# A change to a kernel

A Trainium2 kernel in raw Bass. Each change is traced through the code before it is run; then its result is given, and at the end why.

## The inputs

From the reference program:

~~~python
D_MODEL = 1024
BATCH = 1
SEQ = 512
DEPTH = 2
HEAD_DIM = 64
N_MEM = 256
MEM_HEADS = 4
MEM_WIDTH = MEM_HEADS * HEAD_DIM
RWKV_HEADS = 12
RWKV_WIDTH = RWKV_HEADS * HEAD_DIM
DECAY_LORA = 64
AAA_LORA = 64
GATE_LORA = 128
SHIFT_WIDTH = 3 * RWKV_WIDTH + DECAY_LORA + AAA_LORA + GATE_LORA
A_IN_WIDTH = SHIFT_WIDTH + MEM_WIDTH
A_OUT_WIDTH = RWKV_WIDTH + MEM_WIDTH
DIL_GROUPS = ((128, 1), (512, 4), (2048, 16))
DIL_HEADS_PER_GROUP = 4
DIL_HEADS = DIL_HEADS_PER_GROUP * len(DIL_GROUPS)
DIL_WIDTH = DIL_HEADS * HEAD_DIM
DIL_BLOCK = 128
B_IN_WIDTH = DIL_WIDTH + MEM_WIDTH
B_OUT_WIDTH = DIL_HEADS_PER_GROUP * HEAD_DIM + MEM_WIDTH
D_FF = 2816
CONV_WIDTH = 3
ROPE_THETA = 10000.0
RMS_EPS = 1e-6
LNX_EPS = 64e-5
NEG_INF = -1e30
N_A = DEPTH // 2
N_B = DEPTH - N_A
kernel_name = "yoco_rwkv7_dilated_memory_convffn"
~~~

The reference program's inputs, by name, type and shape:

~~~text
x: float32 [1, 512, 1024]
mem: float32 [1, 256, 1024]
attn_norm: float32 [2, 1024]
a_w_in: float32 [1, 1024, 2816]
a_mu: float32 [1, 2560]
a_w0: float32 [1, 768]
a_w2: float32 [1, 64, 768]
a_a0: float32 [1, 768]
a_a2: float32 [1, 64, 768]
a_g2: float32 [1, 128, 768]
a_k_k: float32 [1, 768]
a_k_a: float32 [1, 768]
a_r_k: float32 [1, 12, 64]
a_lnx_w: float32 [1, 768]
a_lnx_b: float32 [1, 768]
a_w_out: float32 [1, 1024, 1024]
kv_norm: float32 [1024]
kv_w: float32 [1024, 1536]
kv_k_norm: float32 [64]
b_w_in: float32 [1, 1024, 1024]
b_q_norm: float32 [1, 64]
b_w_out: float32 [1, 512, 1024]
mem_norm: float32 [2, 1024]
mem_w_kv: float32 [2, 1024, 512]
mem_q_norm: float32 [2, 64]
mem_k_norm: float32 [2, 64]
ffn_norm: float32 [2, 1024]
ffn_w_up: float32 [2, 1024, 5632]
ffn_conv_w: float32 [2, 3, 5632]
ffn_conv_b: float32 [2, 5632]
ffn_w_down: float32 [2, 2816, 1024]
~~~

## The kernel

This version passes the check below. Parts that the changes do not touch are left out, as marked.

~~~python
from contextlib import ExitStack
import numpy as np
import concourse.bass as bass
from concourse import mybir
F32 = mybir.dt.float32
F32R = mybir.dt.float32r
ALU = mybir.AluOpType
ACT = mybir.ActivationFunctionType
AX = mybir.AxisListType
P = 128
HP = P // 2
T = 512
D = 1024
KD = D // P
HD = 64
NMEM = 256
MEMH = 4
PAIRS = 6
CHUNK = 64
NCH = T // CHUNK
CP = NCH // 2
# ... lines 22 to 25 left out
RES = 4
SLOTS = 4
SLOTW = FT // 2 * P
TILEW = KD * P
LNX_EPS = 64e-5
RMS_EPS = 1e-6
DECAY = -float(np.exp(-0.5))
# ... lines 33 to 46 stand in the diff
G_ATTN0, G_ATTN1, G_KV, G_FFN0, G_FFN1, G_MEM0, G_MEM1 = range(0, 56, 8)
G_KN, G_QN, G_MQ0, G_MQ1, G_MK0, G_MK1, MU_WA, MU_G = range(56, 64)
G_CONV = 64
G_PAIR = G_CONV + 2 * 2 * FT * 4
# ... lines 51 to 57 stand in the diff
def width(n):
    down = any(mlp_tiles(l, f)[1] <= n < mlp_tiles(l, f)[1] + KD for l in range(2) for f in range(2))
    return SLOTW if down else TILEW
# ... lines 61 to 76 left out
def trunk(nc, xT, memT, consts, params, ropes, masks, w_small, w_mem, w_pairs, w_ring, outT):
    ctx = ExitStack()
    with ctx:
        def sb(name, shape):
            return ctx.enter_context(nc.sbuf_tensor(name, shape, F32))
        made = {}
        def sem(name):
            if name not in made:
                made[name] = ctx.enter_context(nc.semaphore(name))
            return made[name]
        y = sb("y", [P, KD, T])
        ring = sb("ring", [P, SLOTS, SLOTW])
        cst = sb("cst", [P, C_END])
        par = sb("par", [P, G_END])
        derived = sb("derived", [P, PAIRS * NPAR + 2])
        rstd = sb("rstd", [P, T])
        mem_k = sb("mem_k", [P, 2, 2, 2, NMEM])
# ... lines 94 to 99 stand in the diff
            x0 = tensor(start, "x0", [P, KD, T])
        with ExitStack() as rwkv_layer:
# ... lines 102 to 107 left out
        w_hi = tensor(ctx, "w_hi", [P, 2, SLOTW], F32R)
        w_lo = tensor(ctx, "w_lo", [P, 2, SLOTW], F32R)
        with ExitStack() as mlp_layer:
            in_hi = tensor(mlp_layer, "in_hi", [P, KD, T], F32R)
# ... lines 112 to 114 left out
            z_lo = tensor(mlp_layer, "z_lo", [P, HALF, T], F32R)
            z_raw = tensor(mlp_layer, "z_raw", [P, 2, T])
# ... lines 117 to 142 stand in the diff
        blk = cst[:, C_BLK:C_BLK + P]
        rot = cst[:, C_ROT:C_ROT + P]
        tri = cst[:, C_TRI:C_TRI + P]
        ident64 = cst[:, C_ID64:C_ID64 + CHUNK]
        head_sel = cst[:, C_SEL:C_SEL + 2]
        reset = cst[:, C_RESET:C_RESET + NCH * PAD]
        rms_eps, lnx_eps = epsb[:, 0:1], epsb[:, 1:2]
        def level(v):
            return cst[:, C_LEV + v * CHUNK:C_LEV + (v + 1) * CHUNK]
        def col(i):
            return par[:, i:i + 1]
# ... lines 154 to 157 left out
        at = [0]
# ... lines 159 to 188 left out
        MT, Rp, S = part(NCH, HD), part(NCH, CHUNK), part(NCH, HD)
# ... lines 190 to 192 left out
        at[0] = rw_late
        hn_a = (part(2, T), part(2, T), part(2, T))
        qm_a = part(2, T)
        memx, memh, mem_rs = part(KD, NMEM), part(KD, NMEM), part(NMEM)
        wmem = part(KD, 2 * MEMH * HD)
        at[0] = rw_late + 8 * T
        qs_a, pm_a, pt_a = part(2, P), part(MEMH, NMEM), part(2, MEMH, T)
        psum = ctx.enter_context(nc.psum_tensor("bank", [P, 8, T], F32))
        bank = [psum[:, i, :] for i in range(8)]
# ... lines 202 to 204 left out
        used = sem("ring_used")
# ... lines 206 to 217 left out
        def by_residue(a):
            return a.rearrange("p (u r) -> p r u", r=RES)
        def step_of(n):
            return n // 2, n % 2, n % 2
        def stats(k, p, b=None):
            at = 16 + 4 * k + 2 * p
# ... lines 224 to 235 stand in the diff
            sp.dma_start(memx, memT).then_inc(sem("mem_in"), 16)
            sp.dma_start(cst[:, :], consts).then_inc(sem("tables_in"), 16)
            sp.dma_start(par[:, :], params).then_inc(sem("tables_in"), 16)
            sp.dma_start(wmem, w_mem[0]).then_inc(sem("wmem_in"), 16)
            sp.dma_start(x0[:, :, :], xT).then_inc(sem("x_in"), 16)
# ... lines 241 to 246 left out
            sp.wait_ge(sem("mv_mm"), 2)
# ... lines 248 to 267 left out
            def stream(n0, n1):
                turns = (n1 - n0) // SLOTS
                if turns > 1:
                    with sp.Fori(0, turns) as i:
                        for b in range(SLOTS):
                            one(SLOTS * i + (n0 + b), n0 + b)
                    n0 += SLOTS * turns
                for n in range(n0, n1):
                    one(n, n)
            def one(n, like):
                if isinstance(n, int) and n < N_SPLIT + SLOTS:
                    sp.wait_ge(used, n - SLOTS + 1)
                else:
                    sp.wait_ge(sem("w_lo"), n - (N_SPLIT + SLOTS - 1))
                ring_tile(n, like % SLOTS, width(like) == SLOTW)
            for n in range(N_SPLIT, N_MLP0):
                one(n, n)
            for half in range(2):
# ... lines 286 to 297 stand in the diff
                stream(up, down)
                stream(down, down + KD)
            for m in range(KD):
                sp.wait_ge(sem("x_up"), 5 * KD + m + 1)
                sp.dma_start(outT[m], x[:, m, :]).then_inc(sem("out"), 16)
            sp.wait_ge(sem("out"), 16 * KD)
        @block.tensor
        def _(pe):
            def mm(out, lhsT, rhs, first=True, last=True):
                return nc.tensor.matmul(out, lhsT, rhs, start=first, stop=last, skip_group_check=True)
            def head_sum(u):
                _, sq, _, n = heads_of(u)
                pe.wait_ge(sem("hn_sqd"), u + 1)
# ... lines 311 to 322 stand in the diff
                        pe.wait_ge(sem(ready[0]), ready[1] + k)
                    ks = slice(base + k * P, base + (k + 1) * P)
# ... lines 325 to 330 stand in the diff
                w = (g if j is None else Q0 + g) % QSLOTS
                pe.wait_ge(sem("q_split"), n + 1)
                for b in range(2):
                    k, ks = 2 * (g % 4) + b, slice(b * P, (b + 1) * P)
                    if j is None and g < 4:
                        pe.wait_ge(sem("h_ready"), k + 1)
# ... lines 337 to 349 left out
                pe.wait_ge(sem("xsq"), k + 1)
                q = mm(bank[7][:, :], ones, y[:, k, :], k == 0, k == KD - 1)
            q.then_inc(sem("x_ss"), 1)
# ... lines 353 to 357 left out
                        pe.wait_ge(sem("hn_sqd"), u - 1)
# ... lines 359 to 377 left out
                pe.wait_ge(sem("hn_sqd"), i + 1)
# ... lines 379 to 656 left out
                pe.wait_ge(sem("w_lo"), n - (N_SPLIT - 1))
# ... lines 658 to 662 left out
                        pe.wait_ge(sem("x_up"), KD * e + m - 1)
                    elif m == KD - 1:
                        pe.wait_ge(sem("x_up"), 1)
# ... lines 666 to 669 left out
            def square_sum(q):
                pe.wait_ge(sem("sq_sum"), (KD - 2) * (q + 1))
                mm(bank[7][:, :], ones, y[:, 0, :], True, False)
                pe.wait_ge(sem("xsq"), KD * (q + 2))
                mm(bank[7][:, :], ones, y[:, KD - 1, :], False, True).then_inc(sem("x_ss"), 1)
            out_product(0, N_OUTA, SLOTS, KD, 0, 1)
            def mlp(l, h_at):
                for half in range(2):
                    up, down = mlp_tiles(l, half)
                    g0 = FT * l + HALF * half
                    def up_pair(p, q):
                        if not isinstance(p, int) or g0 + p >= 2:
                            pe.wait_ge(sem("conv_done"), p + (g0 - 1))
                        for s in range(2):
# ... lines 684 to 686 left out
                            split_product(bank[b][:, :], n, in_hi, in_lo, KD,
                                          ready=("h_ready", h_at + 1) if q == 0 and s == 0 and half == 0 else None)\
# ... lines 689 to 691 left out
                    with pe.Fori(0, 2) as i:
                        for b in range(SLOTS):
                            split_ready(SLOTS * i + (down + b))
                            pe.wait_ge(sem("x_up"), SLOTS * i + (KD * e + b - 1))
                            for k in range(HALF):
# ... lines 697 to 700 left out
                                o = bank[4 + b % 2][:, :]
                                mm(o, w_hi[:, w, ks], z_hi[:, k, :], k == 0, False)
# ... lines 703 to 738 stand in the diff
                r, i, _ = step_of(n)
                rs = slice(r * P, (r + 1) * P)
# ... lines 741 to 749 left out
            def weights(n):
# ... lines 751 to 755 left out
                for b, qs in ((0, range(0, 4)), (0, range(4, 6)), (1, range(4, 6)), (1, range(0, 4))):
                    for q in qs:
                        at = weight_block(b, q)
# ... lines 759 to 762 left out
            def outputs(n):
# ... lines 764 to 768 left out
                for q in range(6):
                    for b in range(2):
                        s = 2 * i + b + (4 * (q - 3) if q >= RES else 0)
                        at = weight_block(b, q)
# ... lines 773 to 791 left out
        def _(act):
            def root(out, in_, count, eps):
                return nc.scalar.activation(out, in_, ACT.Sqrt, bias=eps, scale=1.0 / count)
            def copy(out, in_):
                return nc.scalar.activation(out, in_, ACT.Copy)
            act.wait_ge(sem("mem_in"), 16)
            for k in range(KD):
                nc.scalar.activation(memh[:, k, :], memx[:, k, :], ACT.Square).then_inc(sem("msq"), 1)
            act.wait_ge(sem("x_in"), 16)
            for k in range(KD):
                nc.scalar.activation(y[:, k, :], x0[:, k, :], ACT.Square).then_inc(sem("xsq"), 1)
            act.wait_ge(sem("derived"), 2)
            act.wait_ge(sem("mem_ss"), 1)
            root(mem_rs, bank[6][:, 0:NMEM], D, rms_eps).then_inc(sem("mem_sd"), 1)
            def stream_root(e):
                act.wait_ge(sem("x_ss"), e + 1)
                root(rstd[:, :], bank[7][:, :], D, rms_eps).then_inc(sem("x_sd"), 1)
# ... lines 809 to 839 stand in the diff
                    head_out((U_MK0, U_MK1)[l] + i)
                if l == 0:
                    norm_split(-1, h_hi, y)
                for i in range(2):
                    act.wait_ge(sem("mv_mm"), 2 * l + i + 1)
                    copy(mem_v[:, l, i, :], bank[4 + i][:, 0:NMEM]).then_inc(sem("mv_out"), 1)
# ... lines 846 to 850 left out
            for i, dst in enumerate((kx, rx)):
                act.wait_ge(used, N_LORA + i + 1)
                nc.scalar.activation(dst, bank[4 + i][:, :], ACT.Identity,
                                     scale=derived[:, PAIRS * NPAR + i:PAIRS * NPAR + i + 1]).then_inc(sem("own"), 1)
# ... lines 855 to 1006 left out
            def split(n):
                if n >= N_END:
                    return
                i, w = n % SLOTS, width(n)
                act.wait_ge(landed[i], 16 * (n // SLOTS + 1))
# ... lines 1012 to 1024 stand in the diff
                        split(n)
            act.wait_ge(sem("y_out"), PAIRS)
            split(N_SPLIT)
            for k in range(KD):
                copy(in_hi[:, k, :], y[:, k, :]).then_inc(sem("in_hi"), 1)
# ... lines 1030 to 1034 left out
            def mlp(l):
                for half in range(2):
                    up, down = mlp_tiles(l, half)
                    g0 = FT * l + HALF * half
                    def up_pair(p, q):
                        b = (g0 + q) % 2
                        for s in range(2):
# ... lines 1042 to 1046 left out
                            nc.scalar.activation(conv[:, 2 * b + s, :], bank[2 * b + s][:, :], ACT.Identity,
                                                 scale=tap(l, tile, 2), bias=tap(l, tile, 3)).then_inc(sem("conv_own"), 1)
# ... lines 1049 to 1051 left out
                        copy(z_hi[:, bass.ds(p, 1), :], z_raw[:, b, :].unsqueeze(1)).then_inc(sem("z_hi"), 1)
                    mlp_pairs(act, up_pair)
                    squares(down, 3 * l + 1 + half, 1)
            def split_at(p, n0, q):
                n = n0 + 2 * q
                i, w = n % SLOTS, width(n)
                if isinstance(p, int):
                    return split(n)
                turn = (n0 + 2 * q) // SLOTS + 1
                act.wait_ge(landed[i], 8 * (p - q) + 16 * turn)
                act.wait_ge(used, 2 * p + (n0 - 1))
# ... lines 1063 to 1088 stand in the diff
                if n >= 2:
                    act.wait_ge(sem("da_tr"), 3 * (n - 1))
                for b in range(2):
                    nc.scalar.activation(pr[:, p, b, :], sm[:, p, b, :], ACT.Exp, bias=stats(1, p, b), scale=HD ** -0.5,
                                         accum_out=stats(2, p, b)).then_inc(sem("da_exp"), 1)
            def weights(n):
# ... lines 1095 to 1097 left out
                for b, at in ((0, 0), (1, 8 * P)):
                    act.wait_ge(sem("da_tr"), 3 * n + (1, 3)[b])
                    copy(pT[:, p, at:at + T], bank[(4, 6)[b]][:, :]).then_inc(sem("da_pt"), 1)
# ... lines 1101 to 1114 left out
                copy(in_hi[:, k, :], y[:, k, :]).then_inc(sem("in_hi"), 1)
# ... lines 1116 to 1118 left out
                copy(in_hi[:, k, :], y[:, k, :]).then_inc(sem("in_hi"), 1)
# ... lines 1120 to 1124 left out
        def _(dve):
# ... lines 1126 to 1137 left out
            def scaled(dst, src, gain, by, sig):
                return V.scalar_tensor_tensor(out=dst, in0=src, scalar=gain, in1=by, op0=ALU.mult, op1=ALU.mult)\
                    .then_inc(sem(sig), 1)
            def stream_rstd(e):
                dve.wait_ge(sem("x_sd"), e + 1)
                V.reciprocal(rstd[:, :], rstd[:, :]).then_inc(sem("x_rc"), 1)
                dve.wait_ge(sem("x_rc"), e + 1)
# ... lines 1145 to 1147 left out
                dve.wait_ge(sem("in_hi"), KD + at + k + 1)
                lower(lo[:, k, :], src, hi[:, k, :], sig)
            def norm_split(q, gain, hi, lo, raw, at, x=x):
                for k in range(KD + 1):
                    if 2 <= k < KD:
                        dve.wait_ge(sem("h_ready"), KD * (q + 1) + k - 1)
                    if k < KD:
                        scaled(raw[:, k % 2, :], x[:, k, :], col(gain + k), rstd[:, :], "n_raw")
                    if k:
                        input_low(hi, lo, raw[:, (k - 1) % 2, :], k - 1, at, "h_ready")
            def split(n, like=None):
                if isinstance(n, int) and n >= N_END:
                    return
                like = n if like is None else like
                w = width(like)
                dve.wait_ge(sem("w_hi"), n - (N_SPLIT - 1))
                lower(w_lo[:, like % 2, 0:w], ring[:, like % SLOTS, 0:w], w_hi[:, like % 2, 0:w], "w_lo")
            def head_norm(u, gain):
                raw, _, rs, n = heads_of(u)
                dve.wait_ge(sem("hn_sd"), u + 1)
                V.reciprocal(rs, rs).then_inc(sem("hn_rc"), 1)
                dve.wait_ge(sem("hn_rc"), u + 1)
                if memory_key(u):
                    l, i = u // U_MK1, u % 2
                    for hh in range(2):
                        hs = slice(HD * hh, HD * hh + HD)
                        q = V.scalar_tensor_tensor(out=mem_k[hs, l, i, hh, :], in0=raw[hs], scalar=par[hs, gain:gain + 1],
# ... lines 1175 to 1182 stand in the diff
            norm_split(-1, G_ATTN0, h_hi, h_lo, y, -KD, x0)
            for i in range(2):
                head_norm(i, G_MK0)
# ... lines 1186 to 1188 left out
            def shifted(dst, src, mu, sig):
                V.scalar_tensor_tensor(out=dst[:, 1:T], in0=src[:, 0:T - 1], scalar=mu, in1=dst[:, 1:T],
                                       op0=ALU.mult, op1=ALU.add).then_inc(sem(sig), 1)
# ... lines 1192 to 1348 left out
            def residual(n0, e, slots):
                for m in range(KD):
                    if slots < 1 and m % 2 == 0:
                        dve.wait_ge(sem("out_half"), m // 2 + 1)
                    else:
                        dve.wait_ge(used, n0 + int(slots * (m + 1)))
                    if e:
                        dve.wait_ge(sem("x_up"), KD * (e - 1) + m + 1)
                    elif m == 0:
# ... lines 1358 to 1365 stand in the diff
            split(N_SPLIT + 1)
            residual(N_OUTA, 0, 1)
            stream_rstd(1)
            norm_split(0, G_FFN0, in_hi, in_lo, in_raw, KD)
            def tap(l, tile, k):
                return par[:, bass.ds(4 * tile + (G_CONV + l * 2 * FT * 4 + k), 1)]
            def mlp(l, in_at):
                for half in range(2):
                    up, down = mlp_tiles(l, half)
                    g0 = FT * l + HALF * half
                    def up_pair(p, q):
                        b = (g0 + q) % 2
                        for s in range(2):
                            c = conv[:, 2 * b + s, :]
                            split(2 * p + (up + 2 + s), up + 2 + s + 2 * q)
                            for lag in (1, 2):
# ... lines 1382 to 1385 left out
                                V.scalar_tensor_tensor(out=c[:, lag:T], in0=bank[2 * b + s][:, 0:T - lag],
                                                       scalar=tap(l, 2 * p + (2 * HALF * half + s), 2 - lag), in1=c[:, lag:T],
                                                       op0=ALU.mult, op1=ALU.add)\
                                    .then_inc(sem("conv_one" if lag == 1 else ("conv_gate", "conv_done")[s]), 1)
                        dve.wait_ge(sem("z_hi"), p + (g0 + 1))
                        lower(z_lo[:, bass.ds(p, 1), :], z_raw[:, b, :].unsqueeze(1), z_hi[:, bass.ds(p, 1), :], "z")
# ... lines 1392 to 1419 stand in the diff
                    dve.wait_ge(sem("da_exp"), 2 * (n - 1))
                dve.wait_ge(sem(f"da_sc{b}"), n + 1)
                V.tensor_tensor_reduce(sm[:, p, b, :], psum[:, 2 * b:2 * b + 2, :].rearrange("p b t -> p (b t)")[:, 0:6 * P],
                                       mask[:, r, :], 1.0, -3e38, ALU.add, ALU.max, stats(0, p, b)).then_inc(sem("da_sm"), 1)
            def softmax_bound(n):
                p = n % 2
                dve.wait_ge(sem("da_sm"), 2 * n + 2)
                V.tensor_scalar(stats(1, p), stats(0, p), -HD ** -0.5, None, ALU.mult).then_inc(sem("da_nb"), 1)
# ... lines 1428 to 1452 left out
            dve.wait_ge(sem("w_lo"), N_OUTB + 2 - N_SPLIT)
# ... lines 1454 to 1463 left out
        def _(pool):
            G = nc.gpsimd
            G.memset(mem_k[:, :, :, :, :], 0.0).then_inc(sem("zeroed"), 1)
            def memory_attention(l):
                m = mem_attn[l]
                def token_tile(c, first):
                    g = 4 * l + c
# ... lines 1471 to 1477 stand in the diff
                w = (g if j is None else Q0 + g) % QSLOTS
                if g % 4 == 0:
# ... lines 1480 to 1483 left out
                if j is None:
                    o = g - QSLOTS
                    if o >= 0 and o % 4 == 3:
                        pool.wait_ge(used, o // 4 + 1)
# ... lines 1488 to 1498 left out
                src = ring[:, t, (g % 4) * QW:(g % 4 + 1) * QW]
# ... lines 1500 to 1575 left out
                    pool.wait_ge(sem("xsq"), KD * (q + 1) + m + 1)
                    if m > 1:
                        pool.wait_ge(sem("sq_sum"), (KD - 2) * q + m - 1)
                    G.tensor_tensor(y[:, 0, :], y[:, 0, :], y[:, m, :], ALU.add).then_inc(sem("sq_sum"), 1)
            def mlp(l):
                for half in range(2):
                    g0 = FT * l + HALF * half
                    def up_pair(p, q):
# ... lines 1584 to 1588 left out
                        G.tensor_tensor(z_raw[:, b, :], silu[:, b, :], conv[:, 2 * b + 1, :], ALU.mult).then_inc(sem("z_raw"), 1)
                    mlp_pairs(pool, up_pair)
# ... lines 1591 to 1611 stand in the diff
            mlp(1)
def shape_constants():
    i = np.arange(P)
# ... lines 1615 to 1619 left out
    turn = np.zeros((P, P), np.float32)
# ... lines 1621 to 1637 left out
    rope = np.stack([np.tile(f(ang).T, (4, 1)) for f in (np.cos, np.sin)], axis=1).astype(np.float32)
    tok = np.arange(T).reshape(P, RES).T
    keys = tok.reshape(-1)
    d = i[:, None] - i[None]
    own = [np.where(d >= 0, 0, -1e30), np.where((d >= 0) & (d % 4 == 0), 0, -1e30)]
    masks = []
    for r in range(RES):
# ... lines 1645 to 1650 stand in the diff
    return w.reshape(k // P, P, n // P, P).transpose(2, 1, 0, 3).reshape(n // P, P, k)
def columns(v):
    return v.reshape(-1, P).T
def kernel(**inputs):
# ... lines 1655 to 1658 left out
    cst, rope, masks = shape_constants()
# ... lines 1660 to 1668 left out
    w_ring = np.zeros((N_END, P, SLOTW), f32)
    w_ring[N_LORA:N_LORA + 2, :, 0:TILEW] = w_in[18:20]
    w_ring[N_QM0:N_QM0 + 2, :, 0:TILEW] = w_in[20:22]
    w_ring[N_OUTA:N_OUTA + KD, :, 0:TILEW] = tiles_of(a["a_w_out"][0])
    kv = tiles_of(a["kv_w"])
# ... lines 1674 to 1680 stand in the diff
        u = tiles_of(a["ffn_w_up"][l])
        dn = tiles_of(a["ffn_w_down"][l])
# ... lines 1683 to 1700 left out
    par[:, G_KN] = np.tile(a["kv_k_norm"], 2)
    par[:, G_QN] = np.tile(a["b_q_norm"][0], 2)
# ... lines 1703 to 1720 left out
~~~

## The check

Each version is built for the chip and then run in the instruction-level simulator with its race detector on. The run must end, and the outputs must be finite and agree with the reference within bounds. A version can fail by a data race, a semaphore race, a deadlock, NaN or inf, wrong values, a read of memory that it has not written, or a refusal by the build. The simulator fills memory that was never written with NaN and refuses most reads of bytes that still belong to an earlier tile.

## Change 1, to the kernel above

~~~diff
--- before.py
+++ after.py
@@ -33,14 +33,15 @@
 KRV_BANKS = 2, 3, 2
 NPAR = 10
 MUK, MUR, MUV, PW0, PA0, KKP, KAP, RKP, LNW, LNB = range(NPAR)
-N_LORA, N_QM0, N_OUTA, N_MLP0, N_K, N_V, N_Q, N_QM1, N_OUTB, N_MLP1, N_END = 0, 2, 4, 12, 72, 78, 84, 90, 92, 96, 156
+N_LORA, N_QM0, N_OUTA, N_MLP0, N_QM1, N_Q, N_K, N_V, N_OUTB, N_MLP1, N_END = 0, 2, 4, 12, 72, 74, 80, 86, 92, 96, 156
+QK_TILES = 14
 N_SPLIT = N_OUTA + SLOTS
 QW = TILEW // 4
 QSLOTS = 3
 Q0 = 4 * N_OUTA
 HALF = FT // 2
 UPS = 2 * HALF
-U_MK0, U_QM0, U_MK1, U_K, U_Q, U_QM1, U_END = 0, 2, 4, 6, 12, 18, 20
+U_MK0, U_QM0, U_MK1, U_QM1, U_Q, U_K, U_END = 0, 2, 4, 6, 8, 14, 20
 C_ID, C_ONE, C_BLK, C_ROT, C_TRI, C_ID64, C_SEL, C_LEV = 0, 128, 256, 384, 512, 640, 704, 708
 C_RESET = C_LEV + (LEVELS + 1) * CHUNK
 C_END = C_RESET + NCH * PAD
@@ -51,7 +52,7 @@
 G_END = G_PAIR + PAIRS * NPAR
 ARENA = 26320
 def memory_key(u):
-    return u < U_QM0 or U_MK1 <= u < U_K
+    return u < U_QM0 or U_MK1 <= u < U_QM1
 def mlp_tiles(l, half):
     n = (N_MLP0, N_MLP1)[l] + half * (UPS + KD)
     return n, n + UPS
@@ -94,6 +95,7 @@
         mem_v = sb("mem_v", [P, 2, 2, MEMH * HD])
         stat = sb("stat", [P, 32])
         epsb = sb("epsb", [P, 2])
+        tok = sb("tok", [P, 32])
         def tensor(group, name, shape, dt=F32):
             return group.enter_context(nc.sbuf_tensor(name, shape, dt))
         with ExitStack() as start:
@@ -117,26 +119,24 @@
             conv = tensor(mlp_layer, "conv", [P, 4, T])
             silu = tensor(mlp_layer, "silu", [P, 2, T])
         with ExitStack() as dilated_layer:
+            with ExitStack() as attention:
+                sm = tensor(attention, "sm", [P, 2, 2, 6 * P])
+                pr = tensor(attention, "pr", [P, 2, 2, 6 * P])
+                pT = tensor(attention, "pT", [P, 2, 12 * P])
+            b_hi = tensor(dilated_layer, "b_hi", [P, KD, T], F32R)
+            b_lo = tensor(dilated_layer, "b_lo", [P, KD, T], F32R)
+            rope = tensor(dilated_layer, "rope", [P, 2, T])
+            b_raw = tensor(dilated_layer, "b_raw", [P, 2, T])
+            t1 = tensor(dilated_layer, "t1", [P, 2, T])
+            mask = tensor(dilated_layer, "mask", [P, RES, 6 * P])
+            with ExitStack() as memory:
+                qs_b = tensor(memory, "qs_b", [P, 2, P])
+                pm_b = tensor(memory, "pm_b", [P, MEMH, NMEM])
+                pt_b = tensor(memory, "pt_b", [P, 2, MEMH, T])
             kT = tensor(dilated_layer, "kT", [P, 6, T])
             qT = tensor(dilated_layer, "qT", [P, 6, T])
             vtok = tensor(dilated_layer, "vtok", [P, RES, 6 * P])
             qm_b = tensor(dilated_layer, "qm_b", [P, 2, T])
-            with ExitStack() as projections:
-                rope = tensor(projections, "rope", [P, 2, T])
-                b_hi = tensor(projections, "b_hi", [P, KD, T], F32R)
-                b_lo = tensor(projections, "b_lo", [P, KD, T], F32R)
-                b_raw = tensor(projections, "b_raw", [P, 2, T])
-                hz = tensor(projections, "hz", [P, 2, T])
-                t1 = tensor(projections, "t1", [P, 2, T])
-            with ExitStack() as attention:
-                mask = tensor(attention, "mask", [P, RES, 6 * P])
-                sm = tensor(attention, "sm", [P, 2, 2, 6 * P])
-                pr = tensor(attention, "pr", [P, 2, 2, 6 * P])
-                pT = tensor(attention, "pT", [P, 2, 12 * P])
-            with ExitStack() as memory:
-                qs_b = tensor(memory, "qs_b", [P, 2, P])
-                pm_b = tensor(memory, "pm_b", [P, MEMH, NMEM])
-                pt_b = tensor(memory, "pt_b", [P, 2, MEMH, T])
         cosT, sinT = rope[:, 0, :], rope[:, 1, :]
         ident = cst[:, C_ID:C_ID + P]
         ones = cst[:, C_ONE:C_ONE + P]
@@ -224,12 +224,23 @@
             return stat[:, at:at + 2] if b is None else stat[:, at + b:at + b + 1]
         def weight_block(b, q):
             return ((q if b == 0 else q + 8 if q < RES else q + 2)) * P
+        def heads_of(u):
+            n = NMEM if memory_key(u) else T
+            return hn_a[0][:, u % 2, 0:n], hn_a[1][:, u % 2, 0:n], hn_a[2][:, u % 2, 0:n], n
         def unit(s):
-            return U_K + s if s < 6 else U_K + s - 6
-        def heads_of(u):
-            raw, sq, rs = (hz, y[:, 0:2, :], y[:, 2:4, :]) if u >= U_K else hn_a
-            n = NMEM if memory_key(u) else T
-            return raw[:, u % 2, 0:n], sq[:, u % 2, 0:n], rs[:, u % 2, 0:n], n
+            return U_QM1 + s
+        tok_eps, tok_rstd = tok[:, 0:8], tok[:, 8:16]
+        def tok_stat(u):
+            return tok[:, 16 + 8 * (u % 2):24 + 8 * (u % 2)]
+        def squares_of(u):
+            return y[:, 1 + u % 2, :]
+        sin_part = y[:, 3, :]
+        def tok_wide(u):
+            return y[:, 4 + u % 2, :]
+        def residues(a):
+            return a.rearrange("p (r u) -> p r u", r=RES)
+        def heads_out(u):
+            return qT[:, u - U_Q, :] if u < U_K else kT[:, u - U_K, :]
         block = ctx.enter_context(nc.Block())
         @block.sync
         def _(sp):
@@ -286,12 +297,10 @@
                 up, down = mlp_tiles(0, half)
                 stream(up, down)
                 stream(down, down + KD)
-            stream(N_K, N_K + SLOTS)
+            stream(N_QM1, N_QM1 + SLOTS)
             sp.wait_ge(sem("x_up"), 3 * KD)
             sp.dma_start(rope[:, :, :], ropes).then_inc(sem("rope_in"), 16)
-            stream(N_K + SLOTS, N_MLP1)
-            sp.wait_ge(used, N_OUTB)
-            sp.wait_ge(sem("rope_done"), 12)
+            stream(N_QM1 + SLOTS, N_MLP1)
             sp.dma_start(mask[:, :, :], masks.rearrange("p (r t) -> p r t", t=6 * P)).then_inc(sem("mask_in"), 16)
             for half in range(2):
                 up, down = mlp_tiles(1, half)
@@ -311,12 +320,7 @@
                 if u >= 2:
                     pe.wait_ge(sem("hn_sd"), u - 1)
                 mm(bank[2 + u % 2][:, 0:n], blk, sq).then_inc(sem("hn_ss"), 1)
-            def rope_turn(u):
-                pe.wait_ge(sem("hn_done"), u + 1)
-                if u >= U_K + 2:
-                    pe.wait_ge(sem("rope_done"), u - U_K - 1)
-                mm(bank[4 + u % 2][:, :], rot, hz[:, u % 2, :]).then_inc(sem("rope_mm"), 1)
-            def split_product(out, n, hi, lo, kn, base=0, ready=None, between=lambda k: None):
+            def split_product(out, n, hi, lo, kn, base=0, ready=None, between=lambda k: None, read=None):
                 for k in range(kn):
                     between(k)
                     if ready:
@@ -325,6 +329,8 @@
                     mm(out, w_hi[:, n % 2, ks], hi[:, k, :], k == 0, False)
                     mm(out, w_hi[:, n % 2, ks], lo[:, k, :], False, False)
                     i = mm(out, w_lo[:, n % 2, ks], hi[:, k, :], False, k == kn - 1)
+                    if read and k < kn - 1:
+                        i.then_inc(sem(read), 1)
                 return i
             def quarter(out, j, g, first, last):
                 n = g if j is None else Q0 + 12 * j + g
@@ -703,36 +709,66 @@
                                 mm(o, w_hi[:, w, ks], z_lo[:, k, :], False, False)
                                 q = mm(o, w_lo[:, w, ks], z_hi[:, k, :], False, k == HALF - 1)
                             q.then_inc(used, 1)
-                if l == 0:
-                    square_sum(1)
             mlp(0, KD)
-            for s in range(22):
+            def token_sums():
+                pe.wait_ge(sem("sq_sum"), 2 * (KD - 2))
+                pe.wait_ge(sem("xsq"), 3 * KD)
+                for r in range(RES):
+                    for m in (0, KD - 1):
+                        q = mm(bank[7][:, 2 * r:2 * r + 2], residues(y[:, m, :])[:, r, :], ones[:, 0:2], m == 0, m > 0)
+                q.then_inc(sem("x_ss"), 1)
+            def head_sums(u):
+                pe.wait_ge(sem("hn_sqd"), u + 1)
+                if u >= U_QM1 + 2:
+                    pe.wait_ge(sem("hn_e"), u - U_QM1 - 1)
+                for r in range(RES):
+                    q = mm(bank[2 + u % 2][:, 2 * r:2 * r + 2], residues(squares_of(u))[:, r, :], head_sel)
+                q.then_inc(sem("hn_ss"), 1)
+            def rope_turn(u):
+                if u >= U_Q + 2:
+                    pe.wait_ge(sem("rope_sin"), u - U_Q - 1)
+                mm(bank[4 + u % 2][:, :], rot, b_raw[:, u % 2, :]).then_inc(sem("rope_mm"), 1)
+            def scale_to_features(u):
+                pe.wait_ge(sem("hn_wide"), u - U_QM1 + 1)
+                if u >= U_QM1 + 2:
+                    pe.wait_ge(sem("hn_done"), u - 1)
+                for r in range(RES):
+                    q = nc.tensor.transpose(bank[6 + u % 2][:, r * P:(r + 1) * P], residues(tok_wide(u))[:, r, :], ident)
+                q.then_inc(sem("hn_tr"), 1)
+            def values_to_tokens(i):
+                pe.wait_ge(sem("v_raw"), i + 1)
+                if i < 2:
+                    pe.wait_ge(sem("hn_done"), U_END - 1 + i)
+                else:
+                    pe.wait_ge(sem("v_ev"), i - 1)
+                for r in range(RES):
+                    q = nc.tensor.transpose(bank[6 + i % 2][:, r * P:(r + 1) * P], residues(b_raw[:, i % 2, :])[:, r, :], ident)
+                q.then_inc(sem("v_mm2"), 1)
+            for s in range(21):
                 def behind(k):
-                    if k == 2 and 6 <= s - 1 < 12:
-                        i = s - 7
-                        pe.wait_ge(sem("pos_read"), s)
-                        if i >= 2:
-                            pe.wait_ge(sem("v_ev"), i - 1)
-                        src = by_residue(y[:, (s - 1) % 2, :])
-                        for r in range(RES):
-                            q = nc.tensor.transpose(bank[6 + i % 2][:, r * P:(r + 1) * P], src[:, r, :], ident)
-                        q.then_inc(sem("v_mm2"), 1)
-                    elif k == 2 and 0 <= s - 1 < 20:
-                        head_sum(unit(s - 1))
-                    if k == 3 and 0 <= s - 2 < 18 and not 6 <= s - 2 < 12:
-                        rope_turn(unit(s - 2))
+                    if k == 2 and s == 1:
+                        token_sums()
+                    if k == 2 and 0 <= s - 2 < QK_TILES:
+                        scale_to_features(unit(s - 2))
+                    if k == 3 and 0 <= s - 1 < QK_TILES:
+                        head_sums(unit(s - 1))
+                        if s - 1 >= 2:
+                            rope_turn(unit(s - 1))
+                    if k == 3 and s - 1 >= QK_TILES:
+                        values_to_tokens(s - 1 - QK_TILES)
                 if s < 20:
-                    n = N_K + s
+                    n = N_QM1 + s
                     split_ready(n)
-                    if s >= 2:
-                        pe.wait_ge(sem("pos_read"), s - 1)
-                    split_product(bank[s % 2][:, :], n, b_hi, b_lo, KD, between=behind,
-                                  ready=("h_ready", (2 if s == 0 else 3) * KD + 1) if s in (0, 12) else None)\
-                        .then_inc(used, 1)
+                    if s - 2 >= QK_TILES:
+                        pe.wait_ge(sem("v_raw"), s - 1 - QK_TILES)
+                    elif s >= 2:
+                        pe.wait_ge(sem("hn_sqd"), unit(s - 2) + 1)
+                    q = split_product(bank[s % 2][:, :], n, b_hi, b_lo, KD, between=behind,
+                                      ready=("h_ready", (2 if s == 0 else 3) * KD + 1) if s in (0, 8) else None,
+                                      read="b_read" if s == 7 else None)
+                    q.then_inc(used, 1)
                 else:
-                    behind(2)
                     behind(3)
-            pe.wait_ge(sem("rope_done"), 12)
             pe.wait_ge(sem("hn_done"), U_END)
             pe.wait_ge(sem("v_ev"), 6)
             def scores(n):
@@ -809,31 +845,24 @@
             stream_root(0)
             def norm_split(q, hi, raw):
                 for k in range(KD):
-                    act.wait_ge(sem("n_raw"), KD * (q + 1) + k + 1)
+                    act.wait_ge(sem("n_raw"), KD * {-1: 0, 0: 1, 3: 2}[q] + k + 1)
                     copy(hi[:, k, :], raw[:, k % 2, :]).then_inc(sem("in_hi"), 1)
             def head_out(u):
                 raw, sq, _, n = heads_of(u)
                 if memory_key(u):
                     act.wait_ge(sem("mk_mm"), u + 1 if u < U_QM0 else u - 1)
                 else:
-                    act.wait_ge(used, (N_QM0 + u - U_QM0 if u < U_K else N_K + u - U_K + 6 * (u >= U_Q)) + 1)
+                    act.wait_ge(used, N_QM0 + u - U_QM0 + 1)
                 if u >= 2:
                     act.wait_ge(sem("hn_done"), u - 1)
                     act.wait_ge(sem("hn_ss"), u - 1)
-                if u >= U_K + 2:
-                    act.wait_ge(sem("rope_done"), min(u - U_K - 1, 12))
                 copy(raw, bank[u % 2][:, 0:n])
                 nc.scalar.activation(sq, bank[u % 2][:, 0:n], ACT.Square).then_inc(sem("hn_sqd"), 1)
-                if u >= U_K:
-                    act.wait_ge(sem("hn_sqd"), u + 1)
-                    act.sem_inc(sem("pos_read"), 1)
             def head_root(u):
                 _, _, rs, n = heads_of(u)
                 act.wait_ge(sem("hn_ss"), u + 1)
                 if u >= 2:
                     act.wait_ge(sem("hn_done"), u - 1)
-                if U_K + 2 <= u:
-                    act.wait_ge(sem("rope_done"), min(u - U_K - 1, 12))
                 root(rs, bank[2 + u % 2][:, 0:n], HD, rms_eps).then_inc(sem("hn_sd"), 1)
             def memory_keys_values(l):
                 for i in range(2):
@@ -1012,13 +1041,19 @@
                 if n >= N_SPLIT + 2:
                     act.wait_ge(used, n - 1)
                 copy(w_hi[:, n % 2, 0:w], ring[:, i, 0:w]).then_inc(sem("w_hi"), 1)
+            def gained_high(gain, k):
+                nc.scalar.activation(b_hi[:, k, :], x[:, k, :], ACT.Identity, scale=col(gain + k)).then_inc(sem("in_hi"), 1)
             def squares(n0, e, slots):
                 for m in range(KD):
                     n = n0 + int(slots * (m + 1)) + 1
                     due = (slots == 1 or m % 2 == 1) and n >= N_SPLIT + 2
+                    if e == 2:
+                        act.wait_ge(sem("x_up"), KD * e + m + 1)
+                        gained_high(G_ATTN1, m)
+                        nc.scalar.activation(residues(y[:, m, :]), by_residue(x[:, m, :]), ACT.Square).then_inc(sem("xsq"), 1)
                     if due and m == KD - 1:
                         split(n)
-                    if e in (0, 2, 3):
+                    if e in (0, 3):
                         act.wait_ge(sem("x_up"), KD * e + m + 1)
                         nc.scalar.activation(y[:, m, :], x[:, m, :], ACT.Square).then_inc(sem("xsq"), 1)
                     if due and m < KD - 1:
@@ -1063,26 +1098,53 @@
                 copy(w_hi[:, n % 2, 0:w], ring[:, i, 0:w]).then_inc(sem("w_hi"), 1)
             norm_split(0, in_hi, in_raw)
             mlp(0)
-            stream_root(2)
-            norm_split(1, b_hi, b_raw)
+            act.wait_ge(sem("sq_sum"), 2 * (KD - 2))
+            def token_root(u):
+                act.wait_ge(sem("hn_e"), u - U_QM1 + 1)
+                nc.scalar.activation(tok_stat(u), tok_stat(u), ACT.Sqrt).then_inc(sem("hn_sd"), 1)
+            def heads_raw(u):
+                act.wait_ge(used, N_QM1 + u - U_QM1 + 1)
+                if u >= U_Q + 2:
+                    act.wait_ge(sem("rope_mm"), u - U_Q - 1)
+                    act.wait_ge(sem("rope_cos"), u - U_Q - 1)
+                if u >= U_QM1 + 2:
+                    act.wait_ge(sem("hn_ss"), u - 1)
+                gain = col(G_MQ1 if u < U_Q else G_QN if u < U_K else G_KN)
+                dst = by_residue(qm_b[:, u % 2, :]) if u < U_Q else residues(b_raw[:, u % 2, :])
+                src = by_residue(bank[u % 2][:, :])
+                nc.scalar.activation(dst, src, ACT.Identity, scale=gain)
+                nc.scalar.activation(residues(squares_of(u)), src, ACT.Square).then_inc(sem("hn_sqd"), 1)
+            def values_raw(i):
+                act.wait_ge(used, N_V + i + 1)
+                if i < 2:
+                    act.wait_ge(sem("rope_mm"), 11 + i)
+                    act.wait_ge(sem("rope_cos"), 11 + i)
+                else:
+                    act.wait_ge(sem("v_mm2"), i - 1)
+                copy(residues(b_raw[:, i % 2, :]), by_residue(bank[i % 2][:, :])).then_inc(sem("v_raw"), 1)
             for s in range(21):
-                if 6 <= s - 1 < 12:
-                    i = s - 7
-                    act.wait_ge(sem("v_mm2"), i + 1)
-                    copy(vtok[:, :, i * P:(i + 1) * P], bank[6 + i % 2][:, :].rearrange("p (r f) -> p r f", f=P))\
-                        .then_inc(sem("v_ev"), 1)
-                elif s:
-                    head_root(unit(s - 1))
+                if s == 1:
+                    act.wait_ge(sem("x_ss"), 3)
+                    root(tok_rstd, bank[7][:, 0:8], D, rms_eps).then_inc(sem("x_sd"), 1)
+                if s == 7:
+                    for k in range(3):
+                        act.wait_ge(sem("b_read"), k + 1)
+                        gained_high(G_KV, k)
+                if 0 <= s - 1 < QK_TILES:
+                    token_root(unit(s - 1))
+                if s == 7:
+                    for k in range(3, KD):
+                        if k < KD - 1:
+                            act.wait_ge(sem("b_read"), k + 1)
+                        else:
+                            act.wait_ge(used, N_QM1 + 8)
+                        gained_high(G_KV, k)
                 if s < 20:
-                    if 6 <= s < 12:
-                        act.wait_ge(used, N_K + s + 1)
-                        copy(y[:, s % 2, :], bank[s % 2][:, :]).then_inc(sem("pos_read"), 1)
+                    if s < QK_TILES:
+                        heads_raw(unit(s))
                     else:
-                        head_out(unit(s))
-                    split(N_K + s + 2)
-                if s == 11:
-                    act.wait_ge(used, N_Q)
-                    norm_split(2, b_hi, b_raw)
+                        values_raw(s - QK_TILES)
+                    split(N_QM1 + s + 2)
             def exps(n):
                 p = n % 2
                 act.wait_ge(sem("da_nb"), n + 1)
@@ -1175,8 +1237,11 @@
                                                    in1=rs[hs], op0=ALU.mult, op1=ALU.mult)
                     q.then_inc(sem("hn_done"), 1)
                     return
-                dst = qm_a[:, u % 2, :] if u < U_K else hz[:, u % 2, :] if u < U_QM1 else qm_b[:, u % 2, :]
-                scaled(dst, raw, col(gain), rs, "hn_done")
+                scaled(qm_a[:, u % 2, :], raw, col(gain), rs, "hn_done")
+            def gained_low(gain, k, at):
+                dve.wait_ge(sem("in_hi"), KD + at + k + 1)
+                V.scalar_tensor_tensor(out=b_lo[:, k, :], in0=x[:, k, :], scalar=col(gain + k), in1=b_hi[:, k, :].bitcast(F32),
+                                       op0=ALU.mult, op1=ALU.subtract).then_inc(sem("h_ready"), 1)
             for k in range(KD):
                 scaled(memh[:, k, :], memx[:, k, :], col(G_MEM0 + k), mem_rs, "memh")
             stream_rstd(0)
@@ -1358,8 +1423,12 @@
                         dve.wait_ge(sem("x_in"), 32)
                     V.tensor_tensor(x[:, m, :], bank[out_bank(e, m)][:, :], x[:, m, :], ALU.add).then_inc(sem("x_up"), 1)
                     n = n0 + int(slots * (m + 1)) + 1
+                    if e == 2 and m == KD - 1:
+                        gained_low(G_ATTN1, m, 2 * KD)
                     if (slots == 1 or m % 2 == 1) and n >= N_SPLIT + 2:
                         split(n)
+                    if e == 2 and m < KD - 1:
+                        gained_low(G_ATTN1, m, 2 * KD)
             split(N_SPLIT)
             for k in range(KD):
                 input_low(in_hi, in_lo, y[:, k, :], k, 0, "y_split")
@@ -1392,28 +1461,61 @@
                     mlp_pairs(dve, up_pair)
                     residual(down, 3 * l + 1 + half, 1)
             mlp(0, 2 * KD)
-            stream_rstd(2)
-            dve.wait_ge(sem("x_up"), 3 * KD)
-            norm_split(1, G_KV, b_hi, b_lo, b_raw, 2 * KD)
-            def turn(u):
-                v = u - U_K
-                dve.wait_ge(sem("rope_mm"), v + 1)
-                dve.wait_ge(sem("rope_in"), 16)
-                rz = heads_of(u)[2]
-                V.tensor_tensor(rz, bank[4 + u % 2][:, :], sinT, ALU.mult).then_inc(sem("rope_sin"), 1)
-                dve.wait_ge(sem("rope_sin"), v + 1)
-                dve.wait_ge(sem("rope_cos"), v + 1)
-                dst = kT[:, v, :] if u < U_Q else qT[:, v - 6, :]
-                V.tensor_tensor(dst.rearrange("p (r u) -> p r u", r=RES), by_residue(t1[:, u % 2, :]), by_residue(rz), ALU.add)\
-                    .then_inc(sem("rope_done"), 1)
-            for s in range(22):
-                if 0 <= s - 2 < 18 and not 6 <= s - 2 < 12:
-                    turn(unit(s - 2))
-                if 0 <= s - 1 < 20 and not 6 <= s - 1 < 12:
-                    u = unit(s - 1)
-                    head_norm(u, G_KN if u < U_Q else G_QN if u < U_QM1 else G_MQ1)
-                if s == 11:
-                    norm_split(2, G_ATTN1, b_hi, b_lo, b_raw, 3 * KD)
+            def token_rms():
+                dve.wait_ge(sem("x_ss"), 3)
+                V.tensor_scalar(tok_eps, bank[7][:, 0:8], RMS_EPS / D, RMS_EPS * RMS_EPS, ALU.mult, ALU.add)\
+                    .then_inc(sem("x_eps"), 1)
+                dve.wait_ge(sem("x_sd"), 3)
+                V.reciprocal(tok_rstd, tok_rstd).then_inc(sem("x_rc"), 1)
+                dve.wait_ge(sem("x_eps"), 1)
+            def head_scale(u):
+                n = u - U_QM1 + 1
+                dve.wait_ge(sem("hn_ss"), u + 1)
+                V.scalar_tensor_tensor(out=tok_stat(u), in0=bank[2 + u % 2][:, 0:8], scalar=1.0 / HD, in1=tok_eps,
+                                       op0=ALU.mult, op1=ALU.add).then_inc(sem("hn_e"), 1)
+                if u >= U_Q:
+                    dve.wait_ge(sem("rope_mm"), u - U_Q + 1)
+                    dve.wait_ge(sem("rope_in"), 16)
+                    V.tensor_tensor(sin_part, bank[4 + u % 2][:, :], sinT, ALU.mult).then_inc(sem("rope_sin"), 1)
+                dve.wait_ge(sem("hn_sd"), u + 1)
+                V.reciprocal(tok_stat(u), tok_stat(u)).then_inc(sem("hn_rc"), 1)
+                dve.wait_ge(sem("hn_rc"), u + 1)
+                if n > 2:
+                    dve.wait_ge(sem("hn_tr"), n - 2)
+                V.tensor_copy(tok_wide(u).rearrange("p (h d) -> p h d", d=HD), tok_stat(u).unsqueeze(2).to_broadcast([P, 8, HD]))\
+                    .then_inc(sem("hn_wide"), 1)
+                if u >= U_Q:
+                    dve.wait_ge(sem("rope_sin"), u - U_Q + 1)
+                    dve.wait_ge(sem("rope_cos"), u - U_Q + 1)
+                    V.tensor_tensor(heads_out(u), t1[:, u % 2, :], sin_part, ALU.add).then_inc(sem("rope_done"), 1)
+            def head_scaled(u):
+                dve.wait_ge(sem("hn_tr"), u - U_QM1 + 1)
+                by = residues(bank[6 + u % 2][:, :])
+                if u < U_Q:
+                    dst = by_residue(qm_b[:, u % 2, :])
+                else:
+                    dve.wait_ge(sem("rope_done"), u - U_Q + 1)
+                    dst = residues(heads_out(u))
+                V.tensor_tensor(dst, by, dst, ALU.mult).then_inc(sem("hn_done"), 1)
+            def values_scaled(i):
+                dve.wait_ge(sem("v_mm2"), i + 1)
+                V.tensor_tensor(vtok[:, :, i * P:(i + 1) * P], residues(bank[6 + i % 2][:, :]),
+                                tok_rstd[:, 0:8:2].unsqueeze(2).to_broadcast([P, RES, P]), ALU.mult).then_inc(sem("v_ev"), 1)
+            for s in range(21):
+                if s == 1:
+                    token_rms()
+                if 0 <= s - 2 < QK_TILES:
+                    head_scaled(unit(s - 2))
+                if s == 7:
+                    for k in range(3):
+                        gained_low(G_KV, k, 3 * KD)
+                if 0 <= s - 1 < QK_TILES:
+                    head_scale(unit(s - 1))
+                if s == 7:
+                    for k in range(3, KD):
+                        gained_low(G_KV, k, 3 * KD)
+                if s - 1 >= QK_TILES:
+                    values_scaled(s - 1 - QK_TILES)
             def masked(n, b):
                 r, _, p = step_of(n)
                 if b == 0 and n >= 2:
@@ -1471,7 +1573,7 @@
                     if not first:
                         pool.wait_ge(sem("ma_sc"), 2 * g)
                     G.tensor_copy(m["qs"], m["q"][:, :, bass.ds(c * P, P)]).then_inc(sem("ma_qs"), 1)
-                pool.wait_ge(sem("hn_done"), (U_K, U_END)[l])
+                pool.wait_ge(sem("hn_done"), (U_QM1, U_END)[l])
                 rounds(pool, RES, token_tile)
             def split_quarter(j, g):
                 t = g // 4
@@ -1591,21 +1693,21 @@
             sum_squares(0)
             mlp(0)
             sum_squares(1)
-            pool.wait_ge(sem("w_lo"), N_K + 2 - N_SPLIT)
-            for s in range(21):
-                if s < 20:
-                    n = N_K + s + 2
-                    w = width(n)
-                    pool.wait_ge(sem("w_hi"), n - (N_SPLIT - 1))
-                    G.tensor_tensor(w_lo[:, n % 2, 0:w], ring[:, n % SLOTS, 0:w], w_hi[:, n % 2, 0:w].bitcast(F32),
-                                    ALU.subtract).then_inc(sem("w_lo"), 1)
-                if s and unit(s - 1) < U_QM1 and not 6 <= s - 1 < 12:
-                    u = unit(s - 1)
+            pool.wait_ge(sem("w_lo"), N_QM1 + 2 - N_SPLIT)
+            for s in range(20):
+                u = unit(s)
+                if U_Q <= u < U_END:
+                    v = u - U_Q
                     pool.wait_ge(sem("rope_in"), 16)
-                    pool.wait_ge(sem("hn_done"), u + 1)
-                    if u >= U_K + 2:
-                        pool.wait_ge(sem("rope_done"), u - U_K - 1)
-                    G.tensor_tensor(t1[:, u % 2, :], hz[:, u % 2, :], cosT, ALU.mult).then_inc(sem("rope_cos"), 1)
+                    pool.wait_ge(sem("hn_sqd"), u + 1)
+                    if v >= 2:
+                        pool.wait_ge(sem("rope_done"), v - 1)
+                    G.tensor_tensor(t1[:, u % 2, :], b_raw[:, u % 2, :], cosT, ALU.mult).then_inc(sem("rope_cos"), 1)
+                n = N_QM1 + s + 2
+                w = width(n)
+                pool.wait_ge(sem("w_hi"), n - (N_SPLIT - 1))
+                G.tensor_tensor(w_lo[:, n % 2, 0:w], ring[:, n % SLOTS, 0:w], w_hi[:, n % 2, 0:w].bitcast(F32),
+                                ALU.subtract).then_inc(sem("w_lo"), 1)
             pool.wait_ge(sem("da_y"), 2 * RES)
             memory_attention(1)
             sum_squares(2)
@@ -1645,6 +1747,7 @@
         dist = tok[r][:, None] - keys[None]
         masks += [np.where((dist >= 0) & (dist <= 128), 0, -1e30)] + own
     masks = np.concatenate(masks, axis=1).astype(np.float32)
+    rope = np.ascontiguousarray(rope.reshape(P, 2, P, RES).transpose(0, 1, 3, 2).reshape(P, 2, T))
     return cst, rope, masks
 def tiles_of(w):
     k, n = w.shape
@@ -1674,7 +1777,8 @@
     w_ring[N_K:N_K + 6, :, 0:TILEW] = kv[0:6]
     w_ring[N_V:N_V + 6, :, 0:TILEW] = kv[6:12]
     b_in = tiles_of(a["b_w_in"][0])
-    w_ring[N_Q:N_Q + 8, :, 0:TILEW] = b_in
+    w_ring[N_QM1:N_QM1 + 2, :, 0:TILEW] = b_in[6:8]
+    w_ring[N_Q:N_Q + 6, :, 0:TILEW] = b_in[0:6]
     out_b = tiles_of(a["b_w_out"][0])
     w_ring[N_OUTB:N_OUTB + 4, :, 0:TILEW] = out_b.reshape(4, 2, P, 4 * P).transpose(0, 2, 1, 3).reshape(4, P, TILEW)
     for l in range(2):
~~~

### Trace

1. Hunks in order.
 - Constants: ring order becomes memory queries (72–73), Q (74–79), K (80–85), V (86–91). Units become QM1 6–7, Q 8–13, K 14–19. `QK_TILES` = 14.
 - `memory_key` bound; new `tok` [P,32]; dilated buffers re-laid, `hz` gone.
 - Helpers `heads_of`, `tok_*`, `squares_of`, `sin_part`, `tok_wide`, `residues`, `heads_out`, using y rows 1–5.
 - SP: new stream bounds, and two waits before the mask DMA removed.
 - PE: `b_read`; `square_sum(1)` replaced by `token_sums`; new loop over banks 0–7.
 - ACT: `norm_split` map, `gained_high`, squares in residue order, new loop.
 - DVE: `gained_low`, token statistics, new loop.
 - Pool: `hn_done` bound and loop. Host: rope permuted, weights moved.

2. Layout. `FT` is hidden, but the ring numbering (60 tiles per MLP, two halves of `UPS + KD`) gives `HALF` = 11. In the dilated layer `sm`, `pr` and `pT` take 12288 bytes each and are released, so `b_hi` (16 KiB), `b_lo` (16) and `rope` (4) cover the same 36 KiB. Then come `b_raw` 4, `t1` 4, `mask` 12; the 21 KiB of memory buffers lie over `kT` and `qT`; `kT`, `qT`, `vtok`, `qm_b` add 40. The total is 96 KiB. The MLP layer, whose hidden lines must include `in_lo`, `in_raw`, `z_hi`, also comes to about 96 KiB if those have the evident shapes. The permanent growth is 128 bytes for `tok`. A full sum needs hidden lines.

3. Does `b_hi` overwrite live MLP data, since `gained_high` already runs in the residual with e = 2? Its start coincides with `in_hi`. ACT first waits `x_up` ≥ 17, an increment made after the first down product of half 1, when every up product on PE is complete. `b_lo` follows through `in_hi`. `rope` and `mask` are loaded behind `sp.wait_ge(sem("x_up"), 3 * KD)`, after the last z read. `b_raw` is written only after `used` ≥ 75.

4. Does attention overwrite projections? PE waits `hn_done` ≥ 20 and `v_ev` ≥ 6 before scores. Six earlier units plus 14 `head_scaled` give 20, and the sixth value needs the product at s = 19. So `b_hi`, `b_lo` and `rope` are dead before `sm`, `pr`, `pT`. `mask` no longer shares with projections, which accounts for the removed SP waits. The memory buffers over `kT`/`qT` start behind `pool.wait_ge(sem("da_y"), 2 * RES)`; the increments of `da_y` are left out, but eight steps match its total.

5. Counts. `h_ready`: 8, 16, then 24 by `gained_low(G_ATTN1)` and 32 by `gained_low(G_KV)`. PE waits from 17 at s = 0 and from 25 at s = 8. `in_hi`: the gained waits start at 25 and 33, after 8 + 8 + 8. `n_raw` loses two rounds, and the map `{-1: 0, 0: 1, 3: 2}` gives 16 for the next call. `x_ss`, `x_sd`, `x_rc` each get their third increment from the token path, so a later round 3 still finds 4. All counts agree.

6. Token sums. ACT writes y through `residues`, Pool adds rows 1–6 into row 0, PE takes rows 0 and 7. Each r clears its bank with the first matmul and adds the second before the next r clears: the Trainium skill's PSUM page says a first matmul clears bits and leaves data, so finished columns survive. `bank[7][:, 0:8]` is fully written.

7. Does `heads_raw` destroy squares still needed? Unit 6 writes y row 1 after `act.wait_ge(sem("sq_sum"), 2 * (KD - 2))` = 12, so Pool has read rows 1–6. DVE writes rows 3–5 only after `hn_ss`, which PE issues after `token_sums`. Row 7 and row 0 are not reused there.

8. Algebra. With S the token sum, `tok_eps` is RMS_EPS·(S/D + RMS_EPS), which is eps over the squared token scale. Thus q/sqrt(mean q² + `tok_eps`) equals the normalised head. Gain precedes rotation and the per-head scalar follows it; the scalar is common to both rotated features. V is multiplied by `tok_rstd[:, 0:8:2]`, one column per residue. `head_sel`'s values are set in omitted lines.

9. Order of tokens. `b_raw` is residue-major, the host permutes rope by `(0, 1, 3, 2)` to the same order, and `kT`, `qT` keep it. `qm_b` is written and scaled through `by_residue`, so it stays natural. Transposing `tok_wide` puts feature (h d) on partitions and residue r at column r·128. These agree.

10. First trips. PE s = 0 writes bank 0; s = 1 runs `token_sums` at k = 2 and `head_sums(6)` at k = 3. ACT at s = 1 roots `tok_rstd`, then waits `hn_e` ≥ 1. DVE runs `token_rms` and then emits `hn_e`. At s = 2 PE needs `hn_wide` ≥ 1, made by DVE at s = 1. Bank 7 is reused at s = 3 after `hn_wide` ≥ 2, which follows DVE's `x_sd` wait, so both readers of bank 7 are finished.

11. Those two readers share bank 7: ACT's `root(tok_rstd, bank[7][:, 0:8]...)` and DVE's `V.tensor_scalar(tok_eps, bank[7][:, 0:8]...)` both wait only `x_ss` ≥ 3. The skill's PSUM page says two engines reading one bank and quadrant at once collide on the chip. On hardware this is a real fault. For this check it conflicts in no data: both accesses are reads. Whether the detector counts read against read is not settled by the code, so it remains open.

12. Middle trip, s = 7. PE emits `b_read` 1 and 2, then `scale_to_features(11)`, whose `hn_wide` ≥ 6 came at DVE s = 6. `b_read` 3 follows and frees ACT's first three `gained_high`. At k = 3 `head_sums(12)` needs `hn_sqd` ≥ 13 from ACT s = 6, and `rope_turn(12)` needs `rope_sin` ≥ 3, from unit 10. DVE meanwhile does `head_scaled(11)`, three lows, then `head_scale(12)`, and ACT's `token_root(12)` gets `hn_e`. Row 7 of `b_hi` waits `used` ≥ 80, tile 79 finished. `b_lo` is behind `in_hi`. No cycle, and no overwrite before its last read.

13. Single `sin_part`: does unit u+1 overwrite it too soon? At the next s, `head_scaled` of unit u waits `rope_done` for u before `head_scale` of u+1 writes. `t1` waits `rope_done` v−1; `b_raw` waits `rope_mm` and `rope_cos` of u−2; `tok_wide` waits `hn_tr` of u−2; banks 2–3 wait `hn_e`; banks 4–5 wait `rope_sin`; banks 6–7 wait `hn_done`.

14. Values, i = 0 at s = 14: `b_raw[0]` last served unit 18, so `rope_mm` ≥ 11 is right. The transpose at s = 15 uses bank 6 after `hn_done` ≥ 19, unit 18 finished. At s = 16 bank 0 is rewritten after `v_raw` ≥ 1, and i = 1 uses bank 7 after `hn_done` 20. At s = 20 only `behind(3)` runs, for i = 5. `values_scaled` reads `tok_rstd` without its own `x_rc` wait, but later DVE increments (`hn_rc`) are waited on many times in between.

15. Weights. ACT's `split(72 + s + 2)` waits the tile two back; Pool lowers 74–93, leaving `w_lo` at 86, which DVE expects before tile 94. Pool's rope work for unit s needs only events of PE tiles up to s, while its lowering serves tile s + 2, so no cycle. SP streams 76–95 in five turns with slot parity kept.

16. Operand legality. Pool touches only SBUF (`b_raw`, `cosT`, `t1`). Each new DVE op has at most one PSUM input, outputs in PSUM come only from PE, and the new ops' inputs all start at partition 0. Broadcast views are reads.

17. Forecast: the counts, reuse and algebra close. The riskiest new write is `gained_high(G_KV, k)` over a buffer PE is streaming, closed by `act.wait_ge(sem("b_read"), k + 1)`. The remaining doubt is the unordered pair of reads in bank 7, which would surface as a bank conflict if reads count. A pass is the more likely result.

Verdict before the run: it passes the check (chance of passing: 70 in 100).

### Result

The version failed with a data race.

~~~text
PsumBankConflict: PSUM bank conflict (core 0): Activation READ(bank) and the earlier DVE READ(bank) both use PSUM bank 7, partitions 0-31, and nothing orders them: the earlier instruction is DVE instruction #548 and engine Activation is only synchronized with DVE instructions through #547.
Prior Instruction I-10414 : DVE TensorScalarPtr wait:S[x_ss]>=3 out=[dt.float32@tok_set:[[32, 128], [1, 8]]] in=[dt.float32@bank_set+3584:[[4096, 128], [1, 8]], 0.0000000009765625, 0.000000000001] op0=AluOpType.mult reverse0=False op1=AluOpType.add reverse1=False apply_transpose=False is_tensor_scalar_addr=False is_scalar_tensor_tensor=False is_tensor_tensor_scan=False negate_second_output=False  update:S[x_eps]++1
Current Instruction I-8415 : ACT Activation wait:S[x_ss]>=3 out=[dt.float32@tok_set+8:[[32, 128], [1, 8]]] in=[dt.float32@bank_set+3584:[[4096, 128], [1, 8]], dt.float32@epsb_set:[[2, 128], [1, 1]], 0.0009765625, 0] func=ActivationFunctionType.Sqrt  update:S[x_sd]++1
~~~

## Trying a fix

Step 11 found it: the message's bank 7 readers are DVE #548, which writes `tok_eps` and increments `x_eps`, and ACT's `root(tok_rstd, ...)`. Both wait only `x_ss` ≥ 3. ACT must wait for `x_eps` ≥ 1, because DVE already waits for `x_sd` later.

~~~diff
--- before.py
+++ after.py
@@ -1126,4 +1126,5 @@
                 if s == 1:
                     act.wait_ge(sem("x_ss"), 3)
+                    act.wait_ge(sem("x_eps"), 1)
                     root(tok_rstd, bank[7][:, 0:8], D, rms_eps).then_inc(sem("x_sd"), 1)
                 if s == 7:
~~~

The wait puts ACT's read of bank 7 after DVE's read has completed. It adds no cycle: DVE's `tensor_scalar` needs only `x_ss` ≥ 3, and its wait for `x_sd` comes afterwards. `x_eps` has one increment, so the count is exact. The space total does not change. The remaining risk is a second fault behind the first, in the residue views, the buffer reuse or the left-out lines. A pass is somewhat more likely than not. Chance of passing: 72 in 100.

The patched version passed the check.

The pass confirms that no reported conflict remains and that the added wait closes no cycle; it shows nothing of a chip, where the patched version was not run. The patch cures the fault: ACT's read now follows DVE's. It gives up only the overlap of these two short reads. The try's "ACT must wait" is stronger than needed: moving DVE's `V.tensor_scalar(tok_eps, ...)` behind its existing wait for `x_sd` would order the same two reads. The kept `act.wait_ge(sem("x_ss"), 3)` is now implied by the `x_eps` wait. The printed lines show no other such pair to mend.

## Why change 1 failed

The deciding rule is that two different engines may not touch one PSUM bank and quadrant unordered, even to read; the check enforces it, and the Trainium skill's PSUM page states it.

Before the change ACT's `stream_root(2)` was the single reader: the printed lines of `stream_rstd` touch only `rstd`, after `x_sd`.

A chip would be at risk too: that page reports a ScalarE read overlapping a VectorE read as raising `PSUM_COLLISION`, with mostly wrong data.

The trace in hindsight. Step 11 found the pair, the bank and the shared wait, and called it a real hardware fault. It then wrote "For this check it conflicts in no data: both accesses are reads" and left open whether reads count. That was the false step: it applied the ordinary data-race rule, under which two reads are harmless, to PSUM. The check's wording lists a data race without naming bank conflicts, but the run reported this conflict as one, and the PSUM page that step 11 cites includes reads against reads.

Step 17 repeated the doubt and still forecast a pass. The printed lines sufficed to see that no semaphore stood between the two reads.

Step 10's claim that both readers finish before bank 7 is reused at s = 3 holds, but it orders them against PE, not against each other. The counts rechecked in steps 12 and 14 stand: the patched version changes none of them and passed.

To carry over. When a change adds a second engine reading a PSUM bank and quadrant that one engine read before, look for a semaphore that orders the two readers themselves; a shared wait on the producer does not, and two reads still conflict.
